# A change to a kernel

A Trainium2 kernel in Tile for eight cores. Each change is traced through the code before it is run; then its result is given, and at the end why.

## The inputs

From the reference program:

~~~python
D_MODEL = 1024
BATCH = 1
SEQ = 512
DEPTH = 2
CTX_LEN = 256
GRID_W = 64
HG_WIDTH = D_MODEL // 2
HG_DIM = 128
HG_HEADS = HG_WIDTH // HG_DIM
CHUNK = 64
DA_WIDTH = D_MODEL // 4
DA_HEADS = 4
DA_V = DA_WIDTH // DA_HEADS
DA_QK = DA_V // 2
DA_QK_WIDTH = DA_HEADS * 2 * DA_QK
Q_BLOCK = 128
ROPE_THETA = 10000.0
ROPE_AXIS_DIM = DA_QK // 2
FT_WIDTH = D_MODEL // 4
FT_GROUPS = 4
MIX_WIDTH = HG_WIDTH + DA_WIDTH + FT_WIDTH
IN_SPLITS = (HG_WIDTH, HG_WIDTH, HG_WIDTH, HG_WIDTH, HG_WIDTH, DA_QK_WIDTH, DA_QK_WIDTH, DA_WIDTH, FT_WIDTH)
IN_WIDTH = sum(IN_SPLITS)
FF_HIDDEN = ((8 * D_MODEL // 3 + 255) // 256) * 256
N_MOD = 6
EPS = 1e-6
kernel_name = "hymba_style_hgrn2_diffattn_fnet_dit"
_drawn_inputs = setup_float32
def setup_float32(seed: int = 0) -> dict:
    key = jax.random.key(0)
    ks = jax.random.split(key, 15)
    f32 = jnp.float32
    nrm = lambda k, s: jax.random.normal(k, s, f32)
    return {
        "x": nrm(ks[0], (BATCH, SEQ, D_MODEL)),
        "c": nrm(ks[1], (BATCH, D_MODEL)),
        "ctx": nrm(ks[2], (BATCH, CTX_LEN, D_MODEL)),
        "c_ctx": nrm(ks[3], (D_MODEL,)),
        "w_mod": nrm(ks[4], (DEPTH, D_MODEL, N_MOD * D_MODEL)) * (0.5 * D_MODEL ** -0.5),
        "b_mod": nrm(ks[5], (DEPTH, N_MOD * D_MODEL)) * 0.01,
        "norm_g": 1.0 + 0.02 * nrm(ks[6], (DEPTH, 4, D_MODEL)),
        "w_in": nrm(ks[7], (DEPTH, D_MODEL, IN_WIDTH)) * D_MODEL ** -0.5,
        "w_out": nrm(ks[8], (DEPTH, MIX_WIDTH, D_MODEL)) * MIX_WIDTH ** -0.5,
        "hg_lb_logits": 0.1 * nrm(ks[9], (2, DEPTH, HG_WIDTH)),
        "hg_onorm": 1.0 + 0.02 * nrm(ks[10], (DEPTH, HG_DIM)),
        "da_lambda": 0.1 * nrm(ks[11], (DEPTH, 4, DA_QK)),
        "da_subln": 1.0 + 0.02 * nrm(ks[12], (DEPTH, DA_V)),
        "w_ffn_in": nrm(ks[13], (DEPTH, D_MODEL, 2 * FF_HIDDEN)) * D_MODEL ** -0.5,
        "w_ffn_out": nrm(ks[14], (DEPTH, FF_HIDDEN, D_MODEL)) * FF_HIDDEN ** -0.5,
    }
def setup_float32(seed=0):
    import zlib
    import numpy as np
    out = dict(_drawn_inputs(seed))
    spreads = {}
    factors = {'norm_g': 3.05, 'hg_lb_logits': 8.0, 'hg_onorm': 8.0, 'da_subln': 8.0}
    for name, (base, spread) in spreads.items():
        noise = np.random.default_rng([zlib.crc32(name.encode()), seed]).standard_normal(out[name].shape)
        drawn = base * np.exp(spread * noise) if base else spread * noise
        out[name] = __import__('jax').numpy.asarray(drawn.astype(out[name].dtype))
    for name, factor in factors.items():
        out[name] = (out[name] * factor).astype(out[name].dtype)
    return out
def setup_inputs():
    return {k: jnp.asarray(v).astype(jnp.bfloat16) for k, v in setup_float32(0).items()}
~~~

## The kernel

This version passes the check below. Parts that the changes do not touch are left out, as marked.

~~~python
import math
import numpy as np
import ml_dtypes
import concourse.bass as bass
import concourse.tile as tile
from concourse import mybir
A = mybir.AluOpType
AF = mybir.ActivationFunctionType
AX = mybir.AxisListType
BF = mybir.dt.bfloat16
F32 = mybir.dt.float32
U8 = mybir.dt.uint8
RG = [list(range(8))]
D = 1024
EPS = 1e-6
NT = 96
LAT = 64
def input_shard_spec():
    tok = ("core_a", "core_b", "hbm")
    return {"x": (None, tok, None), "ctx": (None, tok, None)}
def _bf(a):
    return np.ascontiguousarray(np.asarray(a, dtype=np.float64).astype(np.float32)).astype(ml_dtypes.bfloat16)
# ... lines 23 to 33 left out
    j96 = np.zeros((96, 96))
# ... lines 35 to 68 left out
        for R in range(8):
# ... lines 70 to 83 left out
def kernel(tc: tile.TileContext, ins: dict, outs: list) -> None:
    nc = tc.nc
    ACT, DVE, POOL, PE, SP = nc.scalar, nc.vector, nc.gpsimd, nc.tensor, nc.sync
# ... lines 87 to 90 left out
    with tc.sbuf_pool(name="sb", bufs=1) as sb, tc.psum_pool(name="ps", bufs=1) as ps:
        def bank(shape, dt, name, tag="db"):
            return ps.tile(shape, dt, name=name, tag=tag, bufs=2)
        def dep(inst, on):
            tc.add_manual_dep(
                inst.ins, on.ins.name,
                mybir.DependencyInfo(mybir.DependencyClass.Sync, mybir.DependencyReason.DATA), reason="pace",
            )
        def after(inst, on):
            tc.add_manual_dep(
                inst.ins, on.ins.name,
                mybir.DependencyInfo(mybir.DependencyClass.NoSync, mybir.DependencyReason.DATA), reason="order",
            )
        flight = []
        def bulk(out, in_, gate=None, window=900000):
# ... lines 106 to 116 left out
            return d
        def exchange(items, stream=None):
            with tc.collective(
                replica_groups=RG, shared_outs=[o for o, _, _, _ in items], sems=len(items), stream=stream
            ) as cc:
                incs = []
                for (o, i, kind, pat), sem in zip(items, cc.sems):
                    incs.append(cc.remote_dma_broadcast_einops(o, i, remote_sem=sem, **{kind: pat}))
                for (o, i, kind, pat), sem, inc in zip(items, cc.sems, incs):
                    cc.wait_inc(sem, inc, acquire=[o])
        def wide(shape, dt, name):
            return ps.tile(shape, dt, name=name, tag="w", bufs=2)
        def sbt(shape, dt, name, tag=None, bufs=None):
            return sb.tile(shape, dt, name=name, tag=tag or name, bufs=bufs)
# ... lines 131 to 138 left out
        def load_mod(l, off, n, name, gate=None):
            w = sbt([128, 8, n], BF, "wm" + name, tag={256: "hTc", 512: "wfo1", 768: "wm1"}[n])
            b = sbt([1, n], BF, "bm" + name)
            bulk(b[:], bm[l : l + 1, bass.ds(pid * n + off, n)], gate)
            v = wm[l].rearrange("(p k) n -> p k n", p=128)
            s = 4 if n == 256 else 2
            for h in range(0, 8, s):
                bulk(w[:, h : h + s, :], v[:, h : h + s, bass.ds(pid * n + off, n)], gate)
            return w, b
# ... lines 148 to 159 left out
        ident = ij[:, 0:128]
        j96 = ij[0:96, 128:224]
        win, wout, wfi, wfo = ins["w_in"], ins["w_out"], ins["w_ffn_in"], ins["w_ffn_out"]
        def load_u(l, gate=None):
            t = sbt([128, 8, 256], BF, f"wu{l}", tag="wu")
            for h in range(2):
                k4 = slice(4 * h, 4 * h + 4)
                bulk(t[:, k4, :], win[l].rearrange("(k p) n -> p k n", p=128)[:, k4, 3328:3584], gate)
            return t
        def load_g(l, gate=None, t=None):
            if t is None:
                t = sbt([128, 8, 512], BF, f"wg{l}", tag="wg")
            v = win[l].rearrange("(k p) n -> p k n", p=128)
            for h in range(4):
                bulk(t[:, 2 * h : 2 * h + 2, :], v[:, 2 * h : 2 * h + 2, 1024:1536], gate)
            return t
        def load_in(l, gate=None):
            v = win[l].rearrange("(k p) n -> p k n", p=128)
            wq = sbt([128, 8, 128], BF, f"wq{l}", tag="wq")
            bulk(wq[:, :, 0:32], v[:, :, bass.ds(pid * 32 + 2560, 32)], gate)
            bulk(wq[:, :, 64:96], v[:, :, bass.ds(pid * 32 + 2816, 32)], gate)
            wn = sbt([128, 8, 448], BF, f"wn{l}", tag="wn")
            for h in range(2):
                k4 = slice(4 * h, 4 * h + 4)
                bulk(wn[:, k4, 0:128], v[:, k4, bass.ds(hh * 128, 128)], gate)
            for h in range(2):
                k4 = slice(4 * h, 4 * h + 4)
                bulk(wn[:, k4, 128:256], v[:, k4, bass.ds(dr * 512 + hh * 128 + 1536, 128)], gate)
            for h in range(2):
                k4 = slice(4 * h, 4 * h + 4)
                bulk(wn[:, k4, 256:384], v[:, k4, bass.ds(hh * 128 + 512, 128)], gate)
            bulk(wn[:, :, 384:448], v[:, :, bass.ds(hh * 64 + 3072, 64)], gate)
            return wn, wq
        def rotate(wq, gate=None):
            for b in (0, 64):
                src = wq[:, :, b : b + 32].rearrange("p k (a h i) -> p k a h i", a=2, h=2)
                dst = wq[:, :, b + 32 : b + 64].rearrange("p k (a h i) -> p k a h i", a=2, h=2)
                for ax in range(2):
                    i = POOL.tensor_scalar(
                        out=dst[:, :, ax, 0, :], in0=src[:, :, ax, 1, :], scalar1=-1.0, scalar2=None, op0=A.mult
                    )
                    if gate is not None:
                        after(i, gate)
                    i = POOL.tensor_copy(dst[:, :, ax, 1, :], src[:, :, ax, 0, :])
                    if gate is not None:
                        after(i, gate)
        def load_wout(l, gate=None):
            t = sbt([128, 8, D], BF, f"wo{l}", tag="wo")
            v = wout[l].rearrange("(k p) n -> p k n", p=128)
            for h in range(8):
                bulk(t[:, h : h + 1, :], v[:, h : h + 1, :], gate)
            return t
        def load_ffi(l, gate=None):
            t = sbt([128, 8, 704], BF, f"wfi{l}", tag="wfi")
            v = wfi[l].rearrange("(k p) n -> p k n", p=128)
            for h in range(4):
                bulk(t[:, 2 * h : 2 * h + 2, 0:352], v[:, 2 * h : 2 * h + 2, bass.ds(pid * 352, 352)], gate)
                bulk(t[:, 2 * h : 2 * h + 2, 352:704], v[:, 2 * h : 2 * h + 2, bass.ds(pid * 352 + 2816, 352)], gate)
            return t
        def load_ffo(l, js, gate=None):
            v = wfo[l].rearrange("(r q) n -> q r n", r=8)
            ts = []
            for j in js:
                n = 128 if j < 2 else 96
                t = sbt([128, 8, D], BF, f"wfo{l}_{j}", tag=f"wfo{j}" if j < 2 else "wo")
                for h in range(8):
                    bulk(t[0:n, h : h + 1, :], v[128 * j : 128 * j + n, h : h + 1, :], gate)
                ts.append(t)
            return ts
        wu0 = load_u(0)
        bd = sbt([128, 256], BF, "bd")
        bulk(bd[:], cst["bd"][:, :])
        in0 = load_in(0)
        nh = sbt([128, 16], F32, "nh")
        POOL.memset(nh[:], -0.5)
        ones1 = sbt([1, 2], BF, "ones1")
        POOL.memset(ones1[:], 1.0)
        cnum = sbt([128, 2], BF, "cnum")
        POOL.memset(cnum[:, 0:1], 1.0 / D)
        POOL.memset(cnum[:, 1:2], 1.0 / 128)
        th = sbt([128, 2, 8], F32, "cth")
        ACT.activation(th[:], cv[:], AF.Tanh, scale=0.5)
        sc2 = sbt([128, 2, 8], F32, "sc2")
        DVE.scalar_tensor_tensor(out=sc2[:], in0=th[:], scalar=1.0, in1=cv[:], op0=A.add, op1=A.mult)
        sct = sbt([128, 8, 2], BF, "sct")
        DVE.tensor_scalar(
            out=sct[:].rearrange("p k c -> p c k"), in0=sc2[:], scalar1=0.5, scalar2=None, op0=A.mult
        )
        def modulation(wb, nb, name, behind=None):
            w, b = wb
            p = bank([128, nb, 2], F32, "modp")
            for o in range(nb):
                for k in range(8):
                    i = PE.matmul(p[:, o, :], w[:, k, 128 * o : 128 * o + 128], sct[:, k, :], start=(k == 0), stop=False)
                    if behind is not None:
                        after(i, behind)
                PE.matmul(p[:, o, :], b[:, 128 * o : 128 * o + 128], ones1[:], start=False, stop=True)
            mine = sbt([128, nb, 2], F32, "mm" + name)
            DVE.tensor_copy(mine[:], p[:])
            every = sbt([128, 8, nb, 2], F32, "mod" + name)
            exchange([(every[:], mine[:], "repeat", "R p b c -> S p R b c")], "mod")
            return every[:].rearrange("p r b c -> p (r b) c")
        mod0a = modulation(wm0a, 2, "0a")
        idf = sbt([NT, NT], F32, "idf")
        DVE.tensor_copy(idf[:], ident[0:NT, 0:NT])
        xr = sbt([128, 8, NT], F32, "xr")
        xp = bank([128, 8, NT], BF, "xp")
        for k in range(8):
            PE.transpose(xp[:, k, :], xb[:, 128 * k : 128 * k + 128], ident[0:NT, 0:NT])
        DVE.tensor_copy(xr[:], xp[:])
        gp_ = bank([128, 64], BF, "gTp")
        PE.transpose(gp_[:], ng[:], ident[0:64, 0:64])
        gT = sbt([128, 2, 4, 8], F32, "gT")
        DVE.tensor_copy(gT[:].rearrange("p l g k -> p (l g k)"), gp_[:])
        junk = sbt([128, 8, NT], BF, "junkt", tag="junk2")
        def rstd_of(ssq, n, w, dim, eps, name):
            t = sbt([n, w], F32, name + "_t")
            if dim == 1:
                DVE.tensor_scalar(out=t[:], in0=ssq, scalar1=eps, scalar2=None, op0=A.add)
            else:
                POOL.tensor_scalar(out=t[:], in0=ssq, scalar1=1.0 / dim, scalar2=eps, op0=A.mult, op1=A.add)
            r = sbt([n, w], F32, name + "_r")
            POOL.tensor_tensor(out=r[:], in0=t[:], in1=nh[0:n, 0:w], op=A.pow)
            return r
        def spread(r, n, w, name):
            p = bank([128, w, n], F32, "rb" + name)
            for h in range(w):
                PE.matmul(p[:, h, :], r[:, h : h + 1].to_broadcast([n, 128]), idf[0:n, 0:n], start=True, stop=True)
            return p
        def inv_rms(src, n, eps, name):
            sq = sbt([128, 8, NT], BF, "sq" + name, tag="sq", bufs=2)
            ACT.activation(sq[:, :, 0:n], src, AF.Square)
            p = bank([NT, 1], F32, "ss" + name)
            for k in range(8):
                PE.matmul(p[0:n, :], sq[:, k, 0:n], cnum[:, 0:1], start=(k == 0), stop=(k == 7))
            return spread(rstd_of(p[0:n, :], n, 1, 1, eps, "rs" + name), n, 1, name)
        def pieces(n):
            r = [(0, 4, 0, LAT), (4, 8, 0, LAT)]
            return r if n == LAT else r + [(0, 8, LAT, NT - LAT)]
        def vec(v, lo, w, k=8):
            c = 0 if lo == 0 else 1
            return v[:, :, c : c + 1].to_broadcast([128, k, w])
        def row(p, lo, w, k=8):
            return p[:, 0:1, lo : lo + w].to_broadcast([128, k, w])
        def spans(n):
            return ((0, LAT, DVE),) if n == LAT else ((0, LAT, DVE), (LAT, NT - LAT, DVE))
        def scale_of(mod, so, l, gi, name):
            t = sbt([128, 8, 2], F32, name)
            DVE.scalar_tensor_tensor(
                out=t[:], in0=mod[:, 8 * so : 8 * so + 8, :], scalar=1.0,
                in1=gT[:, l, gi, :].unsqueeze(2).to_broadcast([128, 8, 2]), op0=A.add, op1=A.mult,
            )
            return t
        def gate_of(mod, so, l, gi, name):
            t = sbt([128, 8, 2], F32, name)
            DVE.tensor_tensor(
                out=t[:], in0=mod[:, 8 * so : 8 * so + 8, :],
                in1=gT[:, l, gi, :].unsqueeze(2).to_broadcast([128, 8, 2]), op=A.mult,
            )
            return t
        def make_hT(n, a_v, b_v, name, rb=None):
            if rb is None:
                rb = inv_rms(xr[:, :, 0:n], n, EPS, "n" + name)
            xa = sbt([128, 8, NT], F32, "xa" + name, tag="xa")
            for lo, w, E in spans(n):
                E.tensor_tensor(
                    out=xa[:, :, lo : lo + w], in0=xr[:, :, lo : lo + w], in1=vec(a_v, lo, w), op=A.mult
                )
            hT = sbt([128, 8, n], BF, "hT" + name, tag="hTown")
            for k0, k1, lo, w in pieces(n):
                v = xa[:, k0:k1, lo : lo + w]
                DVE.tensor_tensor(out=v, in0=v, in1=row(rb, lo, w, k1 - k0), op=A.mult)
                DVE.tensor_tensor(
                    out=hT[:, k0:k1, lo : lo + w], in0=v, in1=vec(b_v[:, k0:k1, :], lo, w, k1 - k0), op=A.add
                )
            return hT
        def gather_hT(hT, n, name):
            tl = sbt([128, 8, 8, LAT], BF, f"hTl{name}", tag="hTl")
            t2 = None
            items = [(tl[:, k : k + 4], hT[:, k : k + 4, 0:LAT], "repeat", "R p k f -> S p k R f") for k in (0, 4)]
            if n > LAT:
                t2 = sbt([128, 8, 8, NT - LAT], BF, f"hTc{name}", tag="hTc")
                items.append((t2[:], hT[:, :, LAT:NT], "repeat", "R p k f -> S p k R f"))
            exchange(items, "hT")
            return tl, t2
        qr = sbt([128, 768], BF, "qr")
        kr = sbt([128, 768], BF, "kr")
        POOL.memset(qr[:], 0.0)
        POOL.memset(kr[:], 0.0)
        def mixer(l, hT, wu, wg, wins, last, early, hook, tail):
            n = LAT if last else NT
            wn, wq = wins
            parts = gather_hT(hT, NT, f"m{l}")
            lat = parts[0][:].rearrange("p k r t -> p k (r t)")
            ctx = parts[1][:].rearrange("p k r t -> p k (r t)")
            up = bank([128, 2, NT], F32, "up")
            for ct in range(2):
                for k in range(8):
                    PE.matmul(
                        up[:, ct, :], wu[:, k, 128 * ct : 128 * ct + 128], hT[:, k, :], start=(k == 0), stop=(k == 7)
                    )
            uT = sbt([128, 2, NT], BF, f"uT{l}", tag="uT")
# ... lines 362 to 402 left out
            def natural(tiles):
                for i in tiles:
                    p = bank([128, 448], F32, "natp")
                    for k in range(8):
                        lhs = lat[:, k, 128 * i : 128 * i + 128] if i < 4 else ctx[:, k, 128 * i - 512 : 128 * i - 384]
                        after(PE.matmul(p[:], lhs, wn[:, k, :], start=(k == 0), stop=(k == 7)), qlast)
                    done = ACT.copy(nat[:, i, :], p[:, 0:384])
                    DVE.tensor_copy(va[:, i, 0:64], p[:, 384:448])
                return done
# ... lines 412 to 418 left out
            Q = sbt([128, 768], BF, f"Q{l}", tag="Q")
            qth = sbt([128, 768], BF, f"qth{l}", tag="qth")
            vn = sbt([128, 6, 128], BF, f"vn{l}", tag="vn")
            tot2 = sbt([128, 384], F32, f"tot{l}_1", tag="tot1")
            def flips(p, col, tiles, vals=False):
                for i in tiles:
                    j = 3 - i if i < 4 else 9 - i
# ... lines 426 to 508 left out
            def da_step():
                if da:
                    da.pop(0)()
# ... lines 512 to 556 left out
            P = sbt([128, 6, 128], BF, f"P{l}", tag="P")
# ... lines 558 to 604 left out
            AC = sbt([128, 2, 512], BF, f"AC{l}", tag="AC")
# ... lines 606 to 622 left out
            for c in range(8):
                t, h = c // 2, 64 * (c % 2)
                jobs.append((0, 0, c, P[:, t, h : h + 64], t))
                if t % 2:
                    jobs.append((1, 0, c, A128[:, t // 2, h : h + 64], t - 1))
                if t >= 2:
                    for i in range(2):
                        jobs.append((2, 0, c, A256[:, i, 64 * c - 256 : 64 * c - 192], i))
                for i in range(2):
                    jobs.append((3 + (c >= 4), 0, c, AC[:, i, 64 * c : 64 * c + 64], 4 + i))
                if not last:
                    t = 4 + c // 4
                    h = 32 * (c % 4)
                    jobs.append((0, 1, c, P[:, t, h : h + 32], t))
                    if t == 5:
                        jobs.append((1, 1, c, A128[:, 2, h : h + 32], 4))
            jobs.sort(key=lambda j: j[0])
            for i, (_, part, c, lhs, t) in enumerate(jobs):
                same = [x for x, j in enumerate(jobs) if j[1] == part and j[2] // 4 == c // 4]
                o = op[0:LAT, c, :] if part == 0 else op[LAT:NT, c, :]
                pv = PE.matmul(o, lhs, vn[:, t, :], start=(i == same[0]), stop=(i == same[-1]))
            snd = sbt([NT, 8, 128], BF, f"snd{l}", tag="snd")
            for a in (0, 4):
# ... lines 646 to 650 left out
                DVE.copy_predicated(
                    snd[0:n, a : a + 4, :], dirm[0:n, 0:1].unsqueeze(1).to_broadcast([n, 4, 128]), mirror
                )
            orc = sbt([NT, 8, 128], BF, f"orc{l}", tag="orc")
            exchange([(orc[0:n], snd[0:n], "rearrange", "R p S f -> S p R f")], "hg")
            while da:
                da_step()
            tail(pv, dlast)
            gp = bank([128, 4, NT], F32, "gp")
            for h in range(4):
                for k in range(8):
                    PE.matmul(
                        gp[:, h, 0:n], wg[:, k, 128 * h : 128 * h + 128], hT[:, k, 0:n], start=(k == 0), stop=(k == 7)
                    )
            gth = sbt([128, 4, NT], BF, f"gth{l}", tag="gth")
            ACT.activation(gth[:, :, 0:n], gp[:, :, 0:n], AF.Tanh, scale=0.5)
            gg = sbt([128, 4, NT], F32, f"gg{l}", tag="gg")
            DVE.scalar_tensor_tensor(
                out=gg[:, :, 0:n], in0=gth[:, :, 0:n], scalar=1.0, in1=gp[:, :, 0:n], op0=A.add, op1=A.mult
            )
            DVE.tensor_scalar(
                out=gg[:, :, 0:n], in0=gg[:, :, 0:n], scalar1=ohb[:, l : l + 1], scalar2=None, op0=A.mult
            )
            mT = sbt([128, 8, NT], BF, f"mT{l}", tag="mT")
            yp = bank([128, 2, NT], F32, "yp")
            for t in range(2):
                for R in range(8):
                    for c in range(2):
                        PE.matmul(
                            yp[:, t, 0:n], aball[:, R, t, 128 * c : 128 * c + 128], ftc[:, R, c, 0:n],
                            start=(R == 0 and c == 0), stop=(R == 7 and c == 1),
                        )
            ACT.copy(mT[:, 6:8, 0:n], yp[:, :, 0:n])
            mix = sbt([NT, 256], BF, f"mix{l}", tag="mix")
            dT = bank([NT, 8, 68], BF, "dT")
            for R in range(8):
                PE.transpose(dT[0:n, R, 0:65], drc[:, R, 0:n], ident[0:65, 0:65])
            rl = sbt([NT, 8], F32, f"rl{l}", tag="rl")
            DVE.reciprocal(rl[0:n], dT[0:n, :, 64])
            rv = rl[0:n].rearrange("p (h m) -> p h m", m=2)[:, :, 1]
            DVE.tensor_scalar(out=rv, in0=rv, scalar1=nlam[0:n, l : l + 1], scalar2=None, op0=A.mult)
            o2 = sbt([NT, 4, 2, 64], F32, f"o2{l}", tag="o2")
            DVE.tensor_tensor(
                out=o2[0:n].rearrange("p h m d -> p (h m) d"), in0=dT[0:n, :, 0:64],
                in1=rl[0:n].unsqueeze(2).to_broadcast([n, 8, 64]), op=A.mult,
            )
            od = sbt([NT, 4, 64], F32, f"od{l}", tag="od")
            DVE.tensor_tensor(out=od[0:n], in0=o2[0:n, :, 0, :], in1=o2[0:n, :, 1, :], op=A.add)
            osq = sbt([NT, 4, 64], F32, f"osq{l}", tag="osq")
            DVE.tensor_tensor(out=osq[0:n], in0=od[0:n], in1=od[0:n], op=A.mult)
            dss = sbt([NT, 4], F32, f"dss{l}", tag="dss")
            DVE.tensor_reduce(out=dss[0:n], in_=osq[0:n], axis=AX.X, op=A.add)
            drs = rstd_of(dss[0:n], n, 4, 64, EPS, f"drs{l}")
            DVE.tensor_tensor(out=od[0:n], in0=od[0:n], in1=drs[:].unsqueeze(2).to_broadcast([n, 4, 64]), op=A.mult)
            DVE.tensor_tensor(
                out=mix[0:n, :].rearrange("p (h d) -> p h d", h=4), in0=od[0:n],
                in1=slb[0:n, l : l + 1, :].to_broadcast([n, 4, 64]), op=A.mult,
            )
            mp = bank([128, 2, n], BF, "mixp")
            for k in range(2):
                PE.transpose(mp[:, k, :], mix[0:n, 128 * k : 128 * k + 128], ident[0:n, 0:n])
            ACT.copy(mT[:, 4:6, 0:n], mp[:])
            ohp = bank([128, 4, NT], F32, "ohp")
            for h in range(4):
                PE.matmul(ohp[:, h, 0:n], orc[0:n, 2 * h, :], ident[0:n, 0:n], start=True, stop=False)
                PE.matmul(ohp[:, h, 0:n], orc[0:n, 2 * h + 1, :], j96[0:n, 0:n], start=False, stop=True)
            hsq = sbt([128, 4, NT], BF, f"hsq{l}", tag="hsq")
            ACT.activation(hsq[:, :, 0:n], ohp[:, :, 0:n], AF.Square)
            og = sbt([128, 4, NT], F32, f"og{l}", tag="og")
            DVE.tensor_tensor(out=og[:, :, 0:n], in0=ohp[:, :, 0:n], in1=gg[:, :, 0:n], op=A.mult)
            hs = bank([NT, 4], F32, "hs")
            for h in range(4):
                PE.matmul(hs[0:n, h : h + 1], hsq[:, h, 0:n], cnum[:, 1:2], start=True, stop=True)
            hb = spread(rstd_of(hs[0:n, :], n, 4, 1, EPS, f"hrs{l}"), n, 4, f"h{l}")
            DVE.tensor_tensor(out=mT[:, 0:4, 0:n], in0=og[:, :, 0:n], in1=hb[:], op=A.mult)
            return mT
        def residual(yp, n, g_v, eps, name, out=None):
            y = yp[:, :, 0:n]
            rb = inv_rms(y, n, eps, "y" + name)
            t = sbt([128, 8, NT], F32, "yt" + name, tag="ytmp")
            for lo, w, E in spans(n):
                E.tensor_tensor(out=t[:, :, lo : lo + w], in0=yp[:, :, lo : lo + w], in1=vec(g_v, lo, w), op=A.mult)
            for lo, w, E in spans(n):
                v = t[:, :, lo : lo + w]
                E.tensor_tensor(out=v, in0=v, in1=row(rb, lo, w), op=A.mult)
                o = (xr if out is None else out)[:, :, lo : lo + w]
                E.tensor_tensor(out=o, in0=xr[:, :, lo : lo + w], in1=v, op=A.add)
        def ffn(l, hT, n, wi, wo, cb=None):
            parts = gather_hT(hT, n, f"f{l}")
            hid = sbt([128, 3, 8, n], BF, f"hid{l}", tag="hid")
            for j in range(3):
                rj = 128 if j < 2 else 96
                gu = []
                for b, nm in ((0, "fg"), (352, "fu")):
                    p = wide([128, 768], F32, nm)
                    for lo, hi, o in ((0, LAT, 0),) if n == LAT else ((0, LAT, 0), (LAT, NT, 512)):
                        w = 8 * (hi - lo)
                        for k in range(8):
                            t = parts[0] if lo == 0 else parts[1]
                            mm = PE.matmul(
                                p[0:rj, o : o + w], wi[:, k, b + 128 * j : b + 128 * j + rj],
                                t[:, k].rearrange("p r t -> p (r t)"),
                                start=(k == 0), stop=(k == 7),
                            )
                    gu.append(p)
                    if cb is not None:
                        cb(mm)
                        cb = None
                W = 8 * n
                ft = sbt([128, 768], BF, f"ft{l}{j}", tag="ft", bufs=2)
                fs = sbt([128, 768], BF, f"fs{l}{j}", tag="fs", bufs=2)
                for lo, w, t0 in ((0, 512, 0),) if n == LAT else ((0, 512, 0), (512, 256, LAT)):
                    ACT.activation(ft[0:rj, lo : lo + w], gu[0][0:rj, lo : lo + w], AF.Tanh, scale=0.5)
                    DVE.scalar_tensor_tensor(
                        out=fs[0:rj, lo : lo + w], in0=ft[0:rj, lo : lo + w], scalar=1.0, in1=gu[0][0:rj, lo : lo + w],
                        op0=A.add, op1=A.mult,
                    )
                    DVE.tensor_tensor(
                        out=hid[0:rj, j, :, t0 : t0 + w // 8],
                        in0=fs[0:rj, lo : lo + w].rearrange("p (r t) -> p r t", r=8),
                        in1=gu[1][0:rj, lo : lo + w].rearrange("p (r t) -> p r t", r=8), op=A.mult,
                    )
            POOL.memset(hid[96:128, 2], 0.0)
            rec = sbt([128, 8, 3, n], BF, f"hrec{l}", tag="hrec")
            exchange([(rec[:], hid[:], "rearrange", "R p j S t -> S p R j t")])
            yp = wide([128, 8, 128], F32, "ffy")
            cnt = 0
            for j in range(3):
                rj = 128 if j < 2 else 96
                for R in range(8):
                    for b in range(8):
                        PE.matmul(
                            yp[:, b, 0:n], wo[j][0:rj, R, 128 * b : 128 * b + 128], rec[0:rj, R, j, :],
                            start=(cnt == 0 and b % 4 == 0), stop=(cnt == 23 and b % 4 == 3),
                        )
                    cnt += 1
            return yp
        def outproj(mT, n, w):
            yp = wide([128, 8, 128], F32, "opy")
            ks = [6, 7, 4, 5, 0, 1, 2, 3]
            for k in ks:
                for b in range(8):
                    PE.matmul(
                        yp[:, b, 0:n], w[:, k, 128 * b : 128 * b + 128], mT[:, k, 0:n],
                        start=(k == ks[0] and b % 4 == 0), stop=(k == ks[-1] and b % 4 == 3),
                    )
            return yp
        ssx = sbt([NT, 1], F32, "ssx")
        ACT.activation(junk[0:NT].rearrange("p a b -> p (a b)")[:, 0:512], xb[:, 0:512], AF.Square, accum_out=ssx[:])
        ssx2 = sbt([NT, 1], F32, "ssx2")
        ACT.activation(junk[0:NT].rearrange("p a b -> p (a b)")[:, 0:512], xb[:, 512:1024], AF.Square, accum_out=ssx2[:])
        DVE.tensor_tensor(out=ssx[:], in0=ssx[:], in1=ssx2[:], op=A.add)
        rb0 = spread(rstd_of(ssx[:], NT, 1, D, EPS, "rsx"), NT, 1, "x")
        xn = sbt([128, 8, NT], F32, "xn", tag="xa")
        for lo, w, E in spans(NT):
            E.tensor_tensor(out=xn[:, :, lo : lo + w], in0=xr[:, :, lo : lo + w], in1=row(rb0, lo, w), op=A.mult)
        a1 = scale_of(mod0a, 1, 0, 0, "a1_0")
        hT = sbt([128, 8, NT], BF, "hTm0", tag="hTown")
        for k0, k1, lo, w in pieces(NT):
            E = DVE if lo == 0 else POOL
            v = xn[:, k0:k1, lo : lo + w]
            E.tensor_tensor(out=v, in0=v, in1=vec(a1[:, k0:k1, :], lo, w, k1 - k0), op=A.mult)
            hlast = E.tensor_tensor(
                out=hT[:, k0:k1, lo : lo + w], in0=v, in1=vec(mod0a[:, k0:k1, :], lo, w, k1 - k0), op=A.add
            )
        rotate(in0[1], hlast)
        ldf = sbt([128, 1], F32, "ldf")
        DVE.tensor_tensor(out=ldf[:], in0=lbl[:, 1:2], in1=lbl[:, 0:1], op=A.subtract)
# ... lines 819 to 824 left out
        DVE.tensor_scalar(out=fco[:, 1, 0:1], in0=ldt[:], scalar1=-0.25, scalar2=0.25, op0=A.mult, op1=A.add)
        DVE.tensor_scalar(out=fco[:, 1, 1:2], in0=ldt[:], scalar1=0.25, scalar2=0.75, op0=A.mult, op1=A.add)
        DVE.tensor_scalar(out=fco[:, 1, 2:3], in0=fco[:, 1, 0:1], scalar1=-0.5, scalar2=None, op0=A.mult)
        DVE.tensor_scalar(out=fco[:, 1, 3:4], in0=fco[:, 1, 0:1], scalar1=0.5, scalar2=None, op0=A.mult)
# ... lines 829 to 836 left out
        ftc = sbt([96, 8, 2, 96], BF, "ftc")
        wg0 = sbt([128, 8, 512], BF, "wg0", tag="wg")
        nlam = sbt([NT, 2], F32, "nlam")
        ohb = sbt([128, 2], F32, "ohb")
        def early0(g):
            bulk(rope[:], cst["rope"][:, :], g)
            bulk(flip[:], cst["flip"][bass.ds(pid, 1)].rearrange("o p f -> p (o f)"), g)
# ... lines 844 to 850 left out
            bulk(ftc[:].rearrange("p a b c -> p (a b c)"), cst["ft"][bass.ds(pid, 1)].rearrange("o p f -> p (o f)"), g)
        st = {}
        def hook0(gate):
            st["wm0b"] = load_mod(0, 2048, 512, "0b", gate)
            st["wo"] = load_wout(0, gate)
            st["wfi"] = load_ffi(0, gate)
            st["wm1"] = load_mod(1, 0, 768, "1", gate)
            st["wfo"] = load_ffo(0, (0,), gate)
        def tail0(pe, dv):
            m = st["m"] = modulation(st["wm0b"], 4, "0b", pe)
            st["g1"] = gate_of(m, 0, 0, 1, "g1_0")
            st["a2"] = scale_of(m, 2, 0, 2, "a2_0")
            st["g2"] = gate_of(m, 3, 0, 3, "g2_0")
            m1 = st["m1"] = modulation(st["wm1"], 6, "1", pe)
            st["a1_1"] = scale_of(m1, 1, 1, 0, "a1_1")
            st["g1_1"] = gate_of(m1, 2, 1, 1, "g1_1")
            st["a2_1"] = scale_of(m1, 4, 1, 2, "a2_1")
            st["g2_1"] = gate_of(m1, 5, 1, 3, "g2_1")
            st["wfo"] += load_ffo(0, (1,))
            lpr = sbt([NT, 2, 2, 32], F32, "lpr")
            lv = dlb[:].rearrange("p l (a b d) -> p l a b d", a=2, b=2)
            for l in range(2):
                i = DVE.tensor_tensor(out=lpr[:, l], in0=lv[:, l, :, 0, :], in1=lv[:, l, :, 1, :], op=A.mult)
                after(i, dv)
            lsm = sbt([NT, 2, 2], F32, "lsm")
            i = DVE.tensor_reduce(out=lsm[:], in_=lpr[:], axis=AX.X, op=A.add)
            after(i, dv)
            lex = sbt([NT, 2, 2], F32, "lex")
            i = ACT.activation(lex[:], lsm[:], AF.Exp)
            lam_init = [0.8 - 0.6 * math.exp(-0.3 * l) for l in range(2)]
            for l in range(2):
                i = DVE.scalar_tensor_tensor(
                    out=nlam[:, l : l + 1], in0=lex[:, l, 1:2], scalar=-lam_init[l], in1=lex[:, l, 0:1],
                    op0=A.add, op1=A.subtract,
                )
                after(i, dv)
                i = DVE.tensor_scalar(
                    out=slb[:, l, :], in0=slb[:, l, :], scalar1=1.0 - lam_init[l], scalar2=None, op0=A.mult
                )
                after(i, dv)
            i = DVE.tensor_scalar(out=ohb[:], in0=onb[:], scalar1=0.5, scalar2=None, op0=A.mult)
            after(i, dv)
        mT = mixer(0, hT, wu0, wg0, in0, False, early0, hook0, tail0)
        m = st["m"]
        m1 = st["m1"]
        residual(outproj(mT, NT, st["wo"]), NT, st["g1"], EPS, "m0")
        wfo0 = st["wfo"] + load_ffo(0, (2,))
        hT = make_hT(NT, st["a2"], m[:, 8:16, :], "f0")
        nx = {}
        def next_in(g):
            nx["in"] = load_in(1, g)
            nx["u"] = load_u(1, g)
            nx["g"] = load_g(1, g)
        residual(ffn(0, hT, NT, st["wfi"], wfo0, next_in), NT, st["g2"], 4 * EPS, "f0")
        in1, wu1, wg1 = nx["in"], nx["u"], nx["g"]
        rotate(in1[1])
        hT = make_hT(NT, st["a1_1"], m1[:, 0:8, :], "m1")
        def hook1(gate):
            st["wo1"] = load_wout(1, gate)
            st["wfi1"] = load_ffi(1, gate)
            st["wfo1"] = load_ffo(1, (0, 1), gate)
        mT = mixer(1, hT, wu1, wg1, in1, True, lambda g: None, hook1, lambda pe, dv: None)
        residual(outproj(mT, LAT, st["wo1"]), LAT, st["g1_1"], EPS, "m1")
        wfo1 = st["wfo1"] + load_ffo(1, (2,))
        hT = make_hT(LAT, st["a2_1"], m1[:, 24:32, :], "f1")
        finT = sbt([128, 8, LAT], BF, "finT")
        residual(ffn(1, hT, LAT, st["wfi1"], wfo1), LAT, st["g2_1"], 4 * EPS, "f1", finT)
        fp = bank([LAT, 8, 128], BF, "fp")
        for k in range(8):
            PE.transpose(fp[:, k, :], finT[:, k, :], ident)
        fin = sbt([LAT, 8, 128], BF, "fin", tag="xa")
        ACT.copy(fin[:, 0:4], fp[:, 0:4])
        DVE.tensor_copy(fin[:, 4:8], fp[:, 4:8])
        fall = sbt([LAT, 8, D], BF, "fall", tag="wo")
        exchange([(fall[:], fin[:].rearrange("p a b -> p (a b)"), "repeat", "R p f -> S p R f")])
        SP.dma_start(out=outs[0][0].rearrange("(r p) d -> p r d", r=8), in_=fall[:])
~~~

## The check

Each version is built for the chip and then run in the instruction-level simulator with its race detector on. The run must end, and the outputs must be finite and agree with the reference within bounds. A version can fail by a data race, a semaphore race, a deadlock, NaN or inf, wrong values, a read of memory that it has not written, or a refusal by the build. The simulator fills memory that was never written with NaN and refuses most reads of bytes that still belong to an earlier tile. Tile gives a tile its slot at its first write; tiles of one tag take their slots in the order in which the code first writes them, while other ready work may be reordered; a deadlock over slots is found when the kernel is built. The race detector takes semaphore waits and drains, with what follows from them, as order. Queue order serves between TensorE's matmuls and transposes, except in the row-tile case below; on another engine it does not order a compute instruction's write after an earlier compute instruction's read, whatever the distance. It also counts as data races, when nothing orders them, two engines on one PSUM bank and 32-partition quadrant, reads included; two matmuls from different row tiles of one tiling mode into one bank and quadrant; and two Pool instructions in which different Q7 cores both read or both write the same 16 partitions, the cores being counted from each operand's start partition. A wait on an engine's compute instruction covers its earlier compute instructions. Most reads of SBUF or PSUM bytes last written under another tensor's name are refused, padding included.

## Change 1, to the kernel above

~~~diff
--- before.py
+++ after.py
@@ -234,7 +234,8 @@
         POOL.memset(nh[:], -0.5)
         ones1 = sbt([1, 2], BF, "ones1")
         POOL.memset(ones1[:], 1.0)
-        cnum = sbt([128, 2], BF, "cnum")
+        cnum = sbt([128, 3], BF, "cnum")
+        POOL.memset(cnum[:, 2:3], 2.0 / D)
         POOL.memset(cnum[:, 0:1], 1.0 / D)
         POOL.memset(cnum[:, 1:2], 1.0 / 128)
         th = sbt([128, 2, 8], F32, "cth")
@@ -272,12 +273,14 @@
         gT = sbt([128, 2, 4, 8], F32, "gT")
         DVE.tensor_copy(gT[:].rearrange("p l g k -> p (l g k)"), gp_[:])
         junk = sbt([128, 8, NT], BF, "junkt", tag="junk2")
+        kept = {}
         def rstd_of(ssq, n, w, dim, eps, name):
             t = sbt([n, w], F32, name + "_t")
             if dim == 1:
                 DVE.tensor_scalar(out=t[:], in0=ssq, scalar1=eps, scalar2=None, op0=A.add)
             else:
                 POOL.tensor_scalar(out=t[:], in0=ssq, scalar1=1.0 / dim, scalar2=eps, op0=A.mult, op1=A.add)
+            kept[name] = t
             r = sbt([n, w], F32, name + "_r")
             POOL.tensor_tensor(out=r[:], in0=t[:], in1=nh[0:n, 0:w], op=A.pow)
             return r
@@ -286,13 +289,6 @@
             for h in range(w):
                 PE.matmul(p[:, h, :], r[:, h : h + 1].to_broadcast([n, 128]), idf[0:n, 0:n], start=True, stop=True)
             return p
-        def inv_rms(src, n, eps, name):
-            sq = sbt([128, 8, NT], BF, "sq" + name, tag="sq", bufs=2)
-            ACT.activation(sq[:, :, 0:n], src, AF.Square)
-            p = bank([NT, 1], F32, "ss" + name)
-            for k in range(8):
-                PE.matmul(p[0:n, :], sq[:, k, 0:n], cnum[:, 0:1], start=(k == 0), stop=(k == 7))
-            return spread(rstd_of(p[0:n, :], n, 1, 1, eps, "rs" + name), n, 1, name)
         def pieces(n):
             r = [(0, 4, 0, LAT), (4, 8, 0, LAT)]
             return r if n == LAT else r + [(0, 8, LAT, NT - LAT)]
@@ -317,22 +313,6 @@
                 in1=gT[:, l, gi, :].unsqueeze(2).to_broadcast([128, 8, 2]), op=A.mult,
             )
             return t
-        def make_hT(n, a_v, b_v, name, rb=None):
-            if rb is None:
-                rb = inv_rms(xr[:, :, 0:n], n, EPS, "n" + name)
-            xa = sbt([128, 8, NT], F32, "xa" + name, tag="xa")
-            for lo, w, E in spans(n):
-                E.tensor_tensor(
-                    out=xa[:, :, lo : lo + w], in0=xr[:, :, lo : lo + w], in1=vec(a_v, lo, w), op=A.mult
-                )
-            hT = sbt([128, 8, n], BF, "hT" + name, tag="hTown")
-            for k0, k1, lo, w in pieces(n):
-                v = xa[:, k0:k1, lo : lo + w]
-                DVE.tensor_tensor(out=v, in0=v, in1=row(rb, lo, w, k1 - k0), op=A.mult)
-                DVE.tensor_tensor(
-                    out=hT[:, k0:k1, lo : lo + w], in0=v, in1=vec(b_v[:, k0:k1, :], lo, w, k1 - k0), op=A.add
-                )
-            return hT
         def gather_hT(hT, n, name):
             tl = sbt([128, 8, 8, LAT], BF, f"hTl{name}", tag="hTl")
             t2 = None
@@ -346,7 +326,7 @@
         kr = sbt([128, 768], BF, "kr")
         POOL.memset(qr[:], 0.0)
         POOL.memset(kr[:], 0.0)
-        def mixer(l, hT, wu, wg, wins, last, early, hook, tail):
+        def mixer(l, hT, wu, wg, wins, last, early, hook, consts, tail):
             n = LAT if last else NT
             wn, wq = wins
             parts = gather_hT(hT, NT, f"m{l}")
@@ -636,7 +616,7 @@
                     jobs.append((0, 1, c, P[:, t, h : h + 32], t))
                     if t == 5:
                         jobs.append((1, 1, c, A128[:, 2, h : h + 32], 4))
-            jobs.sort(key=lambda j: j[0])
+            jobs.sort(key=lambda j: (1 - j[1], j[0]))
             for i, (_, part, c, lhs, t) in enumerate(jobs):
                 same = [x for x, j in enumerate(jobs) if j[1] == part and j[2] // 4 == c // 4]
                 o = op[0:LAT, c, :] if part == 0 else op[LAT:NT, c, :]
@@ -655,36 +635,11 @@
             exchange([(orc[0:n], snd[0:n], "rearrange", "R p S f -> S p R f")], "hg")
             while da:
                 da_step()
-            tail(pv, dlast)
-            gp = bank([128, 4, NT], F32, "gp")
-            for h in range(4):
-                for k in range(8):
-                    PE.matmul(
-                        gp[:, h, 0:n], wg[:, k, 128 * h : 128 * h + 128], hT[:, k, 0:n], start=(k == 0), stop=(k == 7)
-                    )
-            gth = sbt([128, 4, NT], BF, f"gth{l}", tag="gth")
-            ACT.activation(gth[:, :, 0:n], gp[:, :, 0:n], AF.Tanh, scale=0.5)
-            gg = sbt([128, 4, NT], F32, f"gg{l}", tag="gg")
-            DVE.scalar_tensor_tensor(
-                out=gg[:, :, 0:n], in0=gth[:, :, 0:n], scalar=1.0, in1=gp[:, :, 0:n], op0=A.add, op1=A.mult
-            )
-            DVE.tensor_scalar(
-                out=gg[:, :, 0:n], in0=gg[:, :, 0:n], scalar1=ohb[:, l : l + 1], scalar2=None, op0=A.mult
-            )
-            mT = sbt([128, 8, NT], BF, f"mT{l}", tag="mT")
-            yp = bank([128, 2, NT], F32, "yp")
-            for t in range(2):
-                for R in range(8):
-                    for c in range(2):
-                        PE.matmul(
-                            yp[:, t, 0:n], aball[:, R, t, 128 * c : 128 * c + 128], ftc[:, R, c, 0:n],
-                            start=(R == 0 and c == 0), stop=(R == 7 and c == 1),
-                        )
-            ACT.copy(mT[:, 6:8, 0:n], yp[:, :, 0:n])
+            consts(dlast)
             mix = sbt([NT, 256], BF, f"mix{l}", tag="mix")
             dT = bank([NT, 8, 68], BF, "dT")
             for R in range(8):
-                PE.transpose(dT[0:n, R, 0:65], drc[:, R, 0:n], ident[0:65, 0:65])
+                after(PE.transpose(dT[0:n, R, 0:65], drc[:, R, 0:n], ident[0:65, 0:65]), pv)
             rl = sbt([NT, 8], F32, f"rl{l}", tag="rl")
             DVE.reciprocal(rl[0:n], dT[0:n, :, 64])
             rv = rl[0:n].rearrange("p (h m) -> p h m", m=2)[:, :, 1]
@@ -706,14 +661,40 @@
                 out=mix[0:n, :].rearrange("p (h d) -> p h d", h=4), in0=od[0:n],
                 in1=slb[0:n, l : l + 1, :].to_broadcast([n, 4, 64]), op=A.mult,
             )
+            gp = bank([128, 4, NT], F32, "gp")
+            for h in range(4):
+                for k in range(8):
+                    PE.matmul(
+                        gp[:, h, 0:n], wg[:, k, 128 * h : 128 * h + 128], hT[:, k, 0:n], start=(k == 0), stop=(k == 7)
+                    )
+            gth = sbt([128, 4, NT], BF, f"gth{l}", tag="gth")
+            ACT.activation(gth[:, :, 0:n], gp[:, :, 0:n], AF.Tanh, scale=0.5)
+            gg = sbt([128, 4, NT], F32, f"gg{l}", tag="gg")
+            DVE.scalar_tensor_tensor(
+                out=gg[:, :, 0:n], in0=gth[:, :, 0:n], scalar=1.0, in1=gp[:, :, 0:n], op0=A.add, op1=A.mult
+            )
+            DVE.tensor_scalar(
+                out=gg[:, :, 0:n], in0=gg[:, :, 0:n], scalar1=ohb[:, l : l + 1], scalar2=None, op0=A.mult
+            )
+            mT = sbt([128, 8, NT], BF, f"mT{l}", tag="mT")
+            yp = bank([128, 2, NT], F32, "yp")
+            for t in range(2):
+                for R in range(8):
+                    for c in range(2):
+                        PE.matmul(
+                            yp[:, t, 0:n], aball[:, R, t, 128 * c : 128 * c + 128], ftc[:, R, c, 0:n],
+                            start=(R == 0 and c == 0), stop=(R == 7 and c == 1),
+                        )
+            ACT.copy(mT[:, 6:8, 0:n], yp[:, :, 0:n])
+            tail(pv, dlast)
+            ohp = bank([128, 4, NT], F32, "ohp")
+            for h in range(4):
+                PE.matmul(ohp[:, h, 0:n], orc[0:n, 2 * h, :], ident[0:n, 0:n], start=True, stop=False)
+                PE.matmul(ohp[:, h, 0:n], orc[0:n, 2 * h + 1, :], j96[0:n, 0:n], start=False, stop=True)
             mp = bank([128, 2, n], BF, "mixp")
             for k in range(2):
                 PE.transpose(mp[:, k, :], mix[0:n, 128 * k : 128 * k + 128], ident[0:n, 0:n])
             ACT.copy(mT[:, 4:6, 0:n], mp[:])
-            ohp = bank([128, 4, NT], F32, "ohp")
-            for h in range(4):
-                PE.matmul(ohp[:, h, 0:n], orc[0:n, 2 * h, :], ident[0:n, 0:n], start=True, stop=False)
-                PE.matmul(ohp[:, h, 0:n], orc[0:n, 2 * h + 1, :], j96[0:n, 0:n], start=False, stop=True)
             hsq = sbt([128, 4, NT], BF, f"hsq{l}", tag="hsq")
             ACT.activation(hsq[:, :, 0:n], ohp[:, :, 0:n], AF.Square)
             og = sbt([128, 4, NT], F32, f"og{l}", tag="og")
@@ -724,20 +705,70 @@
             hb = spread(rstd_of(hs[0:n, :], n, 4, 1, EPS, f"hrs{l}"), n, 4, f"h{l}")
             DVE.tensor_tensor(out=mT[:, 0:4, 0:n], in0=og[:, :, 0:n], in1=hb[:], op=A.mult)
             return mT
-        def residual(yp, n, g_v, eps, name, out=None):
-            y = yp[:, :, 0:n]
-            rb = inv_rms(y, n, eps, "y" + name)
-            t = sbt([128, 8, NT], F32, "yt" + name, tag="ytmp")
-            for lo, w, E in spans(n):
-                E.tensor_tensor(out=t[:, :, lo : lo + w], in0=yp[:, :, lo : lo + w], in1=vec(g_v, lo, w), op=A.mult)
-            for lo, w, E in spans(n):
-                v = t[:, :, lo : lo + w]
-                E.tensor_tensor(out=v, in0=v, in1=row(rb, lo, w), op=A.mult)
-                o = (xr if out is None else out)[:, :, lo : lo + w]
-                E.tensor_tensor(out=o, in0=xr[:, :, lo : lo + w], in1=v, op=A.add)
-        def ffn(l, hT, n, wi, wo, cb=None):
+        def ew(out, a, b, n, op):
+            for lo, w in ((0, LAT),) if n == LAT else ((0, LAT), (LAT, NT - LAT)):
+                DVE.tensor_tensor(
+                    out=out[:, :, lo : lo + w], in0=a[:, :, lo : lo + w], in1=b(lo, w), op=op,
+                )
+        def sums(p, c, sq, n, w):
+            for k in range(8):
+                PE.matmul(p[0:n, c : c + 1], sq[:, k, 0:n], cnum[:, w : w + 1], start=(k == 0), stop=(k == 7))
+        def gated(yp, n, g_v, eps, name):
+            ss = bank([NT, 4], F32, "ss" + name, "hb")
+            sq = sbt([128, 8, NT], BF, "sq" + name, tag="sq", bufs=2)
+            for k in (0, 4):
+                ACT.activation(sq[:, k : k + 4, 0:n], yp[:, k : k + 4, 0:n], AF.Square)
+            sums(ss, 0, sq, n, 0)
+            z = sbt([128, 8, NT], F32, "z" + name, tag="fth")
+            ew(z, yp, lambda lo, w: vec(g_v, lo, w), n, A.mult)
+            r1 = rstd_of(ss[0:n, 0:1], n, 1, 1, eps, "r1" + name)
+            rb1 = spread(r1, n, 1, "1" + name)
+            return ss, z, r1, rb1
+        def step(x2, xa, yp, n, g_v, eps, a_v, b_v, name):
+            ss, z, r1, rb1 = gated(yp, n, g_v, eps, name)
+            xz = sbt([128, 8, NT], BF, "xz" + name, tag="xz")
+            ew(xz, xr, lambda lo, w: z[:, :, lo : lo + w], n, A.mult)
+            zz = sbt([128, 8, NT], BF, "zz" + name, tag="sq", bufs=2)
+            ACT.activation(zz[:, :, 0:n], z[:, :, 0:n], AF.Square)
+            sums(ss, 1, zz, n, 0)
+            sums(ss, 2, xz, n, 2)
+            v = sbt([n, 1], F32, "v" + name)
+            rr = sbt([n, 1], F32, "rr" + name)
+            DVE.tensor_tensor(out=rr[:], in0=r1[:], in1=r1[:], op=A.mult)
+            DVE.scalar_tensor_tensor(
+                out=v[:], in0=ss[0:n, 2:3], scalar=r1[:, 0:1], in1=x2[0:n, :], op0=A.mult, op1=A.add
+            )
+            x2n = sbt([n, 1], F32, "x2" + name)
+            DVE.scalar_tensor_tensor(
+                out=x2n[:], in0=ss[0:n, 1:2], scalar=rr[:, 0:1], in1=v[:], op0=A.mult, op1=A.add
+            )
+            r2 = sbt([n, 1], F32, "r2" + name)
+            POOL.tensor_tensor(out=r2[:], in0=x2n[:], in1=nh[0:n, 0:1], op=A.pow)
+            rb2 = spread(r2, n, 1, "2" + name)
+            za = sbt([128, 8, NT], F32, "za" + name, tag="f0")
+            ew(za, z, lambda lo, w: vec(a_v, lo, w), n, A.mult)
+            ew(za, za, lambda lo, w: row(rb1, lo, w), n, A.mult)
+            ew(za, za, lambda lo, w: xa[:, :, lo : lo + w], n, A.add)
+            hT = sbt([128, 8, n], BF, "hT" + name, tag="hTown")
+            for k0, k1, lo, w in pieces(n):
+                v = za[:, k0:k1, lo : lo + w]
+                DVE.tensor_tensor(out=v, in0=v, in1=row(rb2, lo, w, k1 - k0), op=A.mult)
+                DVE.tensor_tensor(
+                    out=hT[:, k0:k1, lo : lo + w], in0=v, in1=vec(b_v[:, k0:k1, :], lo, w, k1 - k0), op=A.add
+                )
+            def update():
+                ew(z, z, lambda lo, w: row(rb1, lo, w), n, A.mult)
+                ew(xr, xr, lambda lo, w: z[:, :, lo : lo + w], n, A.add)
+            return hT, x2n, update
+        def prescale(a_v, n, name):
+            xa = sbt([128, 8, NT], F32, "xa" + name, tag="xa")
+            ew(xa, xr, lambda lo, w: vec(a_v, lo, w), n, A.mult)
+            return xa
+        def ffn(l, hT, n, wi, wo, cb=None, between=None):
             parts = gather_hT(hT, n, f"f{l}")
+            between()
             hid = sbt([128, 3, 8, n], BF, f"hid{l}", tag="hid")
+            POOL.memset(hid[96:128, 2], 0.0)
             for j in range(3):
                 rj = 128 if j < 2 else 96
                 gu = []
@@ -770,9 +801,8 @@
                         in0=fs[0:rj, lo : lo + w].rearrange("p (r t) -> p r t", r=8),
                         in1=gu[1][0:rj, lo : lo + w].rearrange("p (r t) -> p r t", r=8), op=A.mult,
                     )
-            POOL.memset(hid[96:128, 2], 0.0)
-            rec = sbt([128, 8, 3, n], BF, f"hrec{l}", tag="hrec")
-            exchange([(rec[:], hid[:], "rearrange", "R p j S t -> S p R j t")])
+            rec = sbt([128, 3, 8, n], BF, f"hrec{l}", tag="hrec")
+            exchange([(rec[:, j], hid[:, j], "rearrange", "R p S t -> S p R t") for j in range(3)], "hid")
             yp = wide([128, 8, 128], F32, "ffy")
             cnt = 0
             for j in range(3):
@@ -780,7 +810,7 @@
                 for R in range(8):
                     for b in range(8):
                         PE.matmul(
-                            yp[:, b, 0:n], wo[j][0:rj, R, 128 * b : 128 * b + 128], rec[0:rj, R, j, :],
+                            yp[:, b, 0:n], wo[j][0:rj, R, 128 * b : 128 * b + 128], rec[0:rj, j, R, :],
                             start=(cnt == 0 and b % 4 == 0), stop=(cnt == 23 and b % 4 == 3),
                         )
                     cnt += 1
@@ -801,7 +831,7 @@
         ACT.activation(junk[0:NT].rearrange("p a b -> p (a b)")[:, 0:512], xb[:, 512:1024], AF.Square, accum_out=ssx2[:])
         DVE.tensor_tensor(out=ssx[:], in0=ssx[:], in1=ssx2[:], op=A.add)
         rb0 = spread(rstd_of(ssx[:], NT, 1, D, EPS, "rsx"), NT, 1, "x")
-        xn = sbt([128, 8, NT], F32, "xn", tag="xa")
+        xn = sbt([128, 8, NT], F32, "xn", tag="f0")
         for lo, w, E in spans(NT):
             E.tensor_tensor(out=xn[:, :, lo : lo + w], in0=xr[:, :, lo : lo + w], in1=row(rb0, lo, w), op=A.mult)
         a1 = scale_of(mod0a, 1, 0, 0, "a1_0")
@@ -861,12 +891,14 @@
             st["g1"] = gate_of(m, 0, 0, 1, "g1_0")
             st["a2"] = scale_of(m, 2, 0, 2, "a2_0")
             st["g2"] = gate_of(m, 3, 0, 3, "g2_0")
+            st["xa"] = prescale(st["a2"], NT, "0")
             m1 = st["m1"] = modulation(st["wm1"], 6, "1", pe)
             st["a1_1"] = scale_of(m1, 1, 1, 0, "a1_1")
             st["g1_1"] = gate_of(m1, 2, 1, 1, "g1_1")
             st["a2_1"] = scale_of(m1, 4, 1, 2, "a2_1")
             st["g2_1"] = gate_of(m1, 5, 1, 3, "g2_1")
             st["wfo"] += load_ffo(0, (1,))
+        def consts0(dv):
             lpr = sbt([NT, 2, 2, 32], F32, "lpr")
             lv = dlb[:].rearrange("p l (a b d) -> p l a b d", a=2, b=2)
             for l in range(2):
@@ -890,31 +922,42 @@
                 after(i, dv)
             i = DVE.tensor_scalar(out=ohb[:], in0=onb[:], scalar1=0.5, scalar2=None, op0=A.mult)
             after(i, dv)
-        mT = mixer(0, hT, wu0, wg0, in0, False, early0, hook0, tail0)
+        mT = mixer(0, hT, wu0, wg0, in0, False, early0, hook0, consts0, tail0)
         m = st["m"]
         m1 = st["m1"]
-        residual(outproj(mT, NT, st["wo"]), NT, st["g1"], EPS, "m0")
+        yp = outproj(mT, NT, st["wo"])
+        hT, x2, update = step(kept["rsx"], st["xa"], yp, NT, st["g1"], EPS, st["a2"], m[:, 8:16, :], "f0")
         wfo0 = st["wfo"] + load_ffo(0, (2,))
-        hT = make_hT(NT, st["a2"], m[:, 8:16, :], "f0")
         nx = {}
         def next_in(g):
             nx["in"] = load_in(1, g)
             nx["u"] = load_u(1, g)
             nx["g"] = load_g(1, g)
-        residual(ffn(0, hT, NT, st["wfi"], wfo0, next_in), NT, st["g2"], 4 * EPS, "f0")
+        def between0():
+            update()
+            st["xa1"] = prescale(st["a1_1"], NT, "1")
+        yp = ffn(0, hT, NT, st["wfi"], wfo0, next_in, between0)
+        hT, x2, update = step(x2, st["xa1"], yp, NT, st["g2"], 4 * EPS, st["a1_1"], m1[:, 0:8, :], "m1")
         in1, wu1, wg1 = nx["in"], nx["u"], nx["g"]
         rotate(in1[1])
-        hT = make_hT(NT, st["a1_1"], m1[:, 0:8, :], "m1")
+        def early1(gate):
+            update()
+            st["xa2"] = prescale(st["a2_1"], LAT, "2")
         def hook1(gate):
             st["wo1"] = load_wout(1, gate)
             st["wfi1"] = load_ffi(1, gate)
             st["wfo1"] = load_ffo(1, (0, 1), gate)
-        mT = mixer(1, hT, wu1, wg1, in1, True, lambda g: None, hook1, lambda pe, dv: None)
-        residual(outproj(mT, LAT, st["wo1"]), LAT, st["g1_1"], EPS, "m1")
+        mT = mixer(1, hT, wu1, wg1, in1, True, early1, hook1, lambda dv: None, lambda pe, dv: None)
+        yp = outproj(mT, LAT, st["wo1"])
+        hT, x2, update1 = step(x2, st["xa2"], yp, LAT, st["g1_1"], EPS, st["a2_1"], m1[:, 24:32, :], "f1")
         wfo1 = st["wfo1"] + load_ffo(1, (2,))
-        hT = make_hT(LAT, st["a2_1"], m1[:, 24:32, :], "f1")
+        yp = ffn(1, hT, LAT, st["wfi1"], wfo1, None, update1)
         finT = sbt([128, 8, LAT], BF, "finT")
-        residual(ffn(1, hT, LAT, st["wfi1"], wfo1), LAT, st["g2_1"], 4 * EPS, "f1", finT)
+        ss, z, r1, rb1 = gated(yp, LAT, st["g2_1"], 4 * EPS, "e")
+        for k0, k1, lo, w in pieces(LAT):
+            v = z[:, k0:k1, 0:LAT]
+            DVE.tensor_tensor(out=v, in0=v, in1=row(rb1, 0, LAT, 4), op=A.mult)
+            DVE.tensor_tensor(out=finT[:, k0:k1, :], in0=xr[:, k0:k1, 0:LAT], in1=v, op=A.add)
         fp = bank([LAT, 8, 128], BF, "fp")
         for k in range(8):
             PE.transpose(fp[:, k, :], finT[:, k, :], ident)
~~~

### Trace

1. The diff, hunk by hunk.
 - `cnum` becomes [128, 3]; column 2 holds 2/D.
 - `kept[name] = t` saves the pre-power tile of `rstd_of`.
 - `inv_rms`, `make_hT` and `residual` are removed.
 - `mixer` gains `consts`; its job sort key becomes `(1 - j[1], j[0])`.
 - In the mixer tail, `consts(dlast)` and `dT` come first with `after(..., pv)`, then `gp`, `yp`, `tail`, `ohp`, `mixp`, all tag "db".
 - New `ew`, `sums`, `gated`, `step`, `prescale` use PSUM tags "hb" and "db" and SBUF tags "fth", "xz", "sq", "f0", "xa", "hTown".
 - `ffn` calls `between()`, moves the `hid` memset up, lays `rec` out as [128, 3, 8, n] and exchanges three items on stream "hid".
 - `xn` moves to tag "f0"; `tail0` adds a prescale and loses the constants to `consts0`; the driver uses `step`, `update`, `early1`, and a final `gated`.

2. Does the sum of squares stay right? `kept["rsx"]` is ssq/D + EPS, [96, 1], written by POOL under that name. `step` forms `ss2*r1 + x2`, with column 2 equal to (2/D)·sum(x·z), then adds `ss1*rr` with rr = r1². That is mean((x + z·r1)²) + EPS, with EPS counted once and carried by `x2n`. In the first two calls n = 96; in the third n = 64 and `x2[0:n, :]` takes the first rows of a [96, 1] tile. 2/1024 is exact in bf16. The products in `xz` and `zz` are rounded to bf16 and summed in fp32, an error far smaller than the residual's own scale. The value is right.

3. Is `hT` right? `za = z*a; za *= rb1; za += xa`, with xa = x·a, gives (x + z·r1)·a; then `rb2` and `b_v`. xa must be made from the x before update. `tail0` makes it before `update` of step "f0". `between0` runs `update()` and then prescales with `a1_1`, used by step "m1". `early1` does the same with `a2_1` for LAT columns, used by step "f1" at n = 64. Each matches its consumer.

4. Which `update` do the closures call? `between0` runs inside `ffn(0, ...)`, when the name is bound to the first step's function. `early1` runs inside `mixer(1, ...)`, after the second assignment; the third result is named `update1`, so nothing rebinds the name. `ffn(1, ..., None, update1)` gets the third. No call meets `None`.

5. The `ss` bank: three column groups, each with `start=(k == 0)`. Column 0's first matmul clears the bank's bits over partitions 0–95; eight matmuls finish it. Column 1's start clears the bits again. Does it damage column 0? The Trainium skill's PSUM page says only bits are cleared, not data, and column 0 is complete. Columns 1 and 2 run one after the other, so no group is open across another's start. DVE's read of column 0 and the PE writes of column 1 touch one tensor in one bank, and Tile orders any same-bank pair of two engines.

6. PSUM capacity. "db" is 2 banks. "w" is 2 slots of up to 4096 bytes, 4 banks. "hb" with two slots makes 8. Whether left-out lines already use "hb" or another tag is not shown; the printed count just fits.

7. Can `rb1`, held until `update`, starve "db"? In step "f0", rb1 and rb2 take both slots, and no "db" tile comes before `between()`, where rb1's last reads stand. In step "m1", `up` in mixer 1 comes before `early1`. rb2 is released once `hT` is written, so `up` has that slot. Even if later bank tiles want rb1's slot, `update` needs only z, rb1 and xr, none of which depends on `up` or on anything in the mixer, so it is ready work that can go ahead. Its `gate` argument is ignored. No cycle forms.

8. Tag "fth" (z, one slot). Step "f0": z lives until `update` in ffn 0; the next z is written by the next `gated`, after those reads. Step "m1": z lives until `early1`, and the mixer's own "fth" use and the place of the call are left out. If that use comes first in the code it waits on `update`, which step 7 found independent. "f0" holds za only until `hT` is written. "xa" in mixer 1 holds `xa2` to the end of that mixer; no printed mixer line takes that tag. `fin`, also "xa", follows step "f1", the last reader.

9. Unwritten columns: at n = 64, z, xz, za and xa are written on columns 0:64. `zz` reads `z[:, :, 0:n]`, `sums` reads `0:n`, `pieces(64)` stays within LAT, and the final loop uses `0:LAT`. All bytes read were written under those names. The DVE operands pair at most one PSUM tensor (`yp`, `rb1`, `rb2` or `ss`) with SBUF ones; Pool's power has SBUF only.

10. Job order. Part 1 now runs first, into `op[LAT:NT]`, partitions 64–95, one quadrant; part 0 uses quadrants 0–1. For part 1, c 0–3, the first job starts and clears bank 0 in that quadrant; c = 1's first matmul finds its columns' bits clear and overwrites. Bank 1, c 4–7, has its own start. Part 0 restarts in other quadrants. `same` is recomputed on the sorted list, so start and stop sit on the true ends. With `last` there is no part 1, and the order within part 0 is unchanged. All lhs operands have K = 128, so no row tiles differ.

11. The mixer tail. `consts0` writes `nlam`, `slb` and `ohb` before their readers `rv`, `mix` and `gg` in code order. "db" then runs dT, gp, yp, modp, modp, ohp, mixp, hs, hb. dT frees after `o2`, gp after `gg`, yp after its ACT copy. While ohp waits to free after `og`, mixp takes the other slot and frees after its copy; hs takes that. hb comes after the last read of hs, so it can take hs's slot, and `og` needs only `ohp` and `gg`. At most two are live. `after(..., pv)` points backward in the code.

12. The `hid` exchange. `hid[:, j]` is [128, 8, n], sent as "R p S t -> S p R t" into `rec[:, j]`; readers take `rec[0:rj, j, R, :]`. The index order agrees. The j = 2 rows 96:128 are zeroed by the early memset, and DVE writes 0:96 there, so the send reads written bytes. Each item has its own semaphore and its `wait_inc` acquires its slice, the form `gather_hT` has with k slices on "hT". Reuse of `hrec` across layers goes through `shared_outs`; the handshake inside the collective is not printed.

13. In-place hazards. `zz` on ACT and `xz` on DVE read z and xr before `update` rewrites them, and Tile tracks these tiles. `finT` reads xr after `update1`. `yp` is read by ACT and DVE in the same banks, two engines on one tensor, ordered by Tile.

14. Space: "ytmp", 3072 bytes, goes; "xz" adds 1536 and some small columns. "fth" and "f0" may or may not be old tags; the total cannot be formed.

15. Weighing: no fault follows from the printed lines. The riskiest new access is `update` reading `rb1` and `z` inside mixer 1, closed by the independence of `ew(z, z, lambda lo, w: row(rb1, lo, w), n, A.mult)` from the mixer's tiles. The remaining risk is slot pressure in left-out lines. The forecast is that the version passes.

Verdict before the run: it passes the check (chance of passing: 77 in 100).

### Result

The version passed the check.

## Why change 1 passed

A near version read memory that it had not written, or went out of bounds:

~~~text
concourse.bass_interp.WorkerFailure: Worker process crashed during simulation: 1 (exit code 1)
Worker 1 raised RuntimeError: Attempt to read data for sbuf tensor nlam_254 (id: 52) accessed memory that's uninitialized
~~~

From that version to this one:

~~~diff
--- before.py
+++ after.py
@@ -327,5 +327,5 @@
         POOL.memset(qr[:], 0.0)
         POOL.memset(kr[:], 0.0)
-        def mixer(l, hT, wu, wg, wins, last, early, hook, tail):
+        def mixer(l, hT, wu, wg, wins, last, early, hook, consts, tail):
             n = LAT if last else NT
             wn, wq = wins
@@ -636,4 +636,5 @@
             while da:
                 da_step()
+            consts(dlast)
             mix = sbt([NT, 256], BF, f"mix{l}", tag="mix")
             dT = bank([NT, 8, 68], BF, "dT")
@@ -898,4 +899,5 @@
             st["g2_1"] = gate_of(m1, 5, 1, 3, "g2_1")
             st["wfo"] += load_ffo(0, (1,))
+        def consts0(dv):
             lpr = sbt([NT, 2, 2, 32], F32, "lpr")
             lv = dlb[:].rearrange("p l (a b d) -> p l a b d", a=2, b=2)
@@ -921,5 +923,5 @@
             i = DVE.tensor_scalar(out=ohb[:], in0=onb[:], scalar1=0.5, scalar2=None, op0=A.mult)
             after(i, dv)
-        mT = mixer(0, hT, wu0, wg0, in0, False, early0, hook0, tail0)
+        mT = mixer(0, hT, wu0, wg0, in0, False, early0, hook0, consts0, tail0)
         m = st["m"]
         m1 = st["m1"]
@@ -946,5 +948,5 @@
             st["wfi1"] = load_ffi(1, gate)
             st["wfo1"] = load_ffo(1, (0, 1), gate)
-        mT = mixer(1, hT, wu1, wg1, in1, True, early1, hook1, lambda pe, dv: None)
+        mT = mixer(1, hT, wu1, wg1, in1, True, early1, hook1, lambda dv: None, lambda pe, dv: None)
         yp = outproj(mT, LAT, st["wo1"])
         hT, x2, update1 = step(x2, st["xa2"], yp, LAT, st["g1_1"], EPS, st["a2_1"], m1[:, 24:32, :], "f1")
~~~

The change moves the mixer's attention normalisation ahead of `tail(pv, dlast)`. Two of its lines read constants made in layer 0: `scalar1=nlam[0:n, l : l + 1]` in the `rv` scaling, and `slb[0:n, l : l + 1, :]` in the `mix` product. In the kernel before the change, `tail0` wrote `nlam`, `slb` and `ohb`, and `tail` ran before `dT`, so the writes came first in the code.

In the near version there is no `consts` call before `mix`, and those writes are still in `tail0`. The `rv` line therefore reads `nlam` before anything has written it, and Tile, which tracks dependencies from accesses in code order, has no earlier writer to make it wait for. The message names exactly that: "sbuf tensor nlam_254 ... accessed memory that's uninitialized".

The passing version splits the writers into `def consts0(dv)` and calls `consts(dlast)` right after the `da_step` loop, ahead of `dT`. The `nlam` write then precedes its first read, as do the `slb` scaling and the `ohb` write before `gg`. Layer 1 passes `lambda dv: None`; both columns were already written by the `for l in range(2)` loop in layer 0.

The deciding rule, that a read needs an earlier write, comes from the check's description and the message.

On a chip. No chip run of this version is shown, and a pass in the simulator leaves that open.

The trace in hindsight. Step 11 decided it: `consts0` "writes `nlam`, `slb` and `ohb` before their readers". Step 11 lists "modp, modp, ohp, mixp, hs, hb" as the "db" order after `yp`, with `consts0` before; that order holds for layer 0 only, since layer 1's `tail` makes no `modp`. Steps 6, 8 and 14 rested on left-out lines for banks, "fth" and space; the pass settles those for the build and simulator.

To carry over. When a block of readers is moved ahead of a callback, list every tile the callback writes that the block reads, and check that each of those writes still stands earlier in the code.
